# A change to a kernel

A Trainium2 kernel in Tile for eight cores. Each change is traced through the code before it is run; then its result is given, and at the end why.

## The inputs

From the reference program:

~~~python
D_MODEL = 1024
BATCH = 1
SEQ = 2048
DEPTH = 1
N_MEM = 256
MIX_WIDTH = D_MODEL
CONV_WIDTH = MIX_WIDTH // 2
CONV_GROUPS = 8
CONV_K = 3
GLA_HEADS = 4
GLA_DV = (MIX_WIDTH - CONV_WIDTH) // GLA_HEADS
GLA_DK = GLA_DV // 2
GLA_K_TOTAL = GLA_HEADS * GLA_DK
GLA_V_TOTAL = GLA_HEADS * GLA_DV
GLA_LOWRANK = 16
GLA_GATE_NORM = 16.0
GLA_CHUNK = 64
XA_HEADS = 4
XA_HEAD_DIM = D_MODEL // XA_HEADS
D_FF = 4 * D_MODEL
EPS = 1e-6
SPLITS = [CONV_WIDTH, CONV_WIDTH, CONV_WIDTH,
          GLA_K_TOTAL, GLA_K_TOTAL, GLA_V_TOTAL, GLA_V_TOTAL,
          GLA_LOWRANK, GLA_LOWRANK]
W_IN_COLS = int(sum(SPLITS))
kernel_name = "hybrid_conv_gla_memxattn_encoder_block"
_drawn_inputs = setup_float32
def setup_float32(seed: int = 0) -> dict:
    key = jax.random.key(0)
    ks = jax.random.split(key, 24)
    L, D = DEPTH, D_MODEL
    nrm = lambda k, shape, fan_in: jax.random.normal(k, shape, jnp.float32) * (fan_in ** -0.5)
    gain = lambda k, shape: 1.0 + 0.01 * jax.random.normal(k, shape, jnp.float32)
    bias = lambda k, shape: 0.1 * jax.random.normal(k, shape, jnp.float32)
    return {
        "x": jax.random.normal(ks[0], (BATCH, SEQ, D), jnp.float32),
        "mem": jax.random.normal(ks[1], (BATCH, N_MEM, D), jnp.float32),
        "mix_norm": gain(ks[2], (L, D)),
        "w_in": nrm(ks[3], (L, D, W_IN_COLS), D),
        "conv_w": nrm(ks[4], (L, CONV_K, CONV_WIDTH), CONV_K),
        "conv_norm": gain(ks[5], (L, CONV_WIDTH)),
        "w_af": nrm(ks[6], (L, GLA_LOWRANK, GLA_K_TOTAL), GLA_LOWRANK),
        "b_af": bias(ks[7], (L, GLA_K_TOTAL)),
        "w_ab": nrm(ks[8], (L, GLA_LOWRANK, GLA_K_TOTAL), GLA_LOWRANK),
        "b_ab": bias(ks[9], (L, GLA_K_TOTAL)),
        "gla_norm": gain(ks[10], (L, GLA_DV)),
        "w_out": nrm(ks[11], (L, MIX_WIDTH, D), MIX_WIDTH),
        "xa_norm": gain(ks[12], (L, D)),
        "mem_norm": gain(ks[13], (L, D)),
        "w_xq": nrm(ks[14], (L, D, D), D),
        "w_xkv": nrm(ks[15], (L, D, 2 * D), D),
        "w_xo": nrm(ks[16], (L, D, D), D),
        "mlp_norm": gain(ks[17], (L, D)),
        "w_up": nrm(ks[18], (L, D, D_FF), D),
        "w_down": nrm(ks[19], (L, D_FF, D), D_FF),
        "final_norm": gain(ks[20], (D,)),
    }
def setup_float32(seed=0):
    import zlib
    import numpy as np
    out = dict(_drawn_inputs(seed))
    spreads = {}
    factors = {'mix_norm': 4.293,
     'conv_norm': 8.0,
     'b_af': 5.133,
     'b_ab': 4.993,
     'gla_norm': 8.0,
     'xa_norm': 8.0,
     'mem_norm': 8.0,
     'mlp_norm': 7.247,
     'final_norm': 5.925}
    for name, (base, spread) in spreads.items():
        noise = np.random.default_rng([zlib.crc32(name.encode()), seed]).standard_normal(out[name].shape)
        drawn = base * np.exp(spread * noise) if base else spread * noise
        out[name] = __import__('jax').numpy.asarray(drawn.astype(out[name].dtype))
    for name, factor in factors.items():
        out[name] = (out[name] * factor).astype(out[name].dtype)
    return out
def setup_inputs():
    return {k: jnp.asarray(v).astype(jnp.bfloat16) for k, v in setup_float32(0).items()}
~~~

## The kernel

This version passes the check below.

~~~python
import numpy as np
import concourse.bass as bass
import concourse.tile as tile
from concourse import mybir
BF = mybir.dt.bfloat16
F32 = mybir.dt.float32
FH = mybir.dt.float16
AF = mybir.ActivationFunctionType
OP = mybir.AluOpType
AX = mybir.AxisListType
EPS = 1e-6
T = 256
GROUPS = [list(range(8))]
def input_shard_spec():
    return {}
def bcast(ap, n):
    return ap.unsqueeze(len(ap.shape)).to_broadcast(list(ap.shape) + [n])
def kernel(tc, ins, outs):
    nc = tc.nc
    V, S, G, PE = nc.vector, nc.scalar, nc.gpsimd, nc.tensor
    out = outs[0] if isinstance(outs, (list, tuple)) else outs
    pid = nc.partition_id()
    import ml_dtypes
    bf = ml_dtypes.bfloat16
    ident_np = np.eye(128, dtype=bf)
    ones_np = np.ones((128, 128), dtype=bf)
    blk_np = np.kron(np.eye(2), np.ones((64, 64))).astype(bf)
    cb_np = np.concatenate([ident_np, ones_np, blk_np], axis=1)
    sidx = np.arange(128)[:, None]
    cidx = np.arange(128)[None, :]
    mask_np = np.tile((sidx <= cidx).astype(np.uint16), (1, 4))
    rst = np.ones((128, 512), np.float32)
    rst[:, ::128] = 0.0
    rst8 = np.ones((128, 32), np.float32)
    rst8[:, ::8] = 0.0
    cf_np = np.concatenate([rst, rst8], axis=1)
    pm = np.zeros((8, 128, 36), np.float32)
    for r in range(8):
        for j in range(8):
            pm[r, :, 0 + j] = j < r
            pm[r, :, 8 + j] = j < r
            pm[r, :, 16 + j] = j > r
            pm[r, :, 24 + j] = j > r
        pm[r, 0, 32] = r > 0
        pm[r, 1, 32] = r < 7
    t_id = nc.inline_tensor(np.eye(128, dtype=np.float16), name="cid")
    t_cb = nc.inline_tensor(cb_np, name="cbk")
    t_mask = nc.inline_tensor(mask_np, name="cmask")
    t_cf = nc.inline_tensor(cf_np, name="cfk")
    t_pm = nc.inline_tensor(pm, name="cpm")
    x = ins["x"][0]
    mem = ins["mem"][0]
    W = {k: ins[k][0].rearrange("(k p) n -> p k n", p=128)
         for k in ("w_in", "w_out", "w_xq", "w_xkv", "w_xo", "w_up", "w_down")}
    from contextlib import ExitStack
    with ExitStack() as es:
        cst = es.enter_context(tc.tile_pool(name="cst", bufs=1))
        wp = es.enter_context(tc.tile_pool(name="wp", bufs=8))
        big = es.enter_context(tc.tile_pool(name="big", bufs=1))
        wk = es.enter_context(tc.tile_pool(name="wk", bufs=2))
        ps = es.enter_context(tc.tile_pool(name="ps", bufs=8, space=bass.MemoryType.PSUM))
        def psum(shape, dt=F32, name="bank"):
            return ps.tile(shape, dt, tag="bank", name=name)
        xt = big.tile([128, 2, 1024], BF, tag="k4", bufs=8, name="xt")
        xh = big.tile([2, 1024], BF, name="xh")
        for b in range(2):
            nc.sync.dma_start(out=xt[:, b, :], in_=x[bass.ds(pid * 256 + b * 128, 128), :])
        xv = x.rearrange("(r t) d -> r t d", r=8)
        cbk = cst.tile([128, 384], BF, name="cbk")
        S.dma_start(out=cbk[:], in_=t_cb[:])
        idh = cst.tile([128, 128], FH, name="idh")
        S.dma_start(out=idh[:], in_=t_id[:])
        ident, ones, blk1 = cbk[:, 0:128], cbk[:, 128:256], cbk[:, 256:384]
        gb = cst.tile([128, 64], BF, name="gb")
        gf = cst.tile([128, 64], F32, name="gf")
        def colvec(ap1d):
            return ap1d.rearrange("(k p) -> p k", p=128)
        def small(eng, off, n, src):
            with nc.allow_non_contiguous_dma(reason="small parameter vectors"):
                eng.dma_start(out=gb[:, off:off + n], in_=src)
        small(S, 0, 8, colvec(ins["mix_norm"][0]))
        pmt = cst.tile([128, 36], F32, name="pmt")
        G.dma_start(out=xh[0:1, :], in_=xv[bass.ds((pid + 7) % 8, 1), 255, :])
        G.dma_start(out=xh[1:2, :], in_=xv[bass.ds((pid + 1) % 8, 1), 0, :])
        G.dma_start(out=pmt[:], in_=t_pm[bass.ds(pid, 1), :, :].rearrange("a p f -> (a p) f"))
        def wchunk(key, k0, k1, c0, c1, eng=nc.sync):
            n = (k1 - k0) * (c1 - c0)
            t = wp.tile([128, n], BF, tag="w", name="w_" + key)
            v = t[:].rearrange("p (k n) -> p k n", k=k1 - k0)
            eng.dma_start(out=v, in_=W[key][:, k0:k1, c0:c1])
            return v
        wlr = cst.tile([128, 8, 32], BF, name="wlr")
        nc.sync.dma_start(out=wlr[:], in_=W["w_in"][:, :, 3072:3104])
        w_qk = wchunk("w_in", 0, 8, 1536, 2048)
        w_v = wchunk("w_in", 0, 8, 2048, 2560)
        wab = cst.tile([32, 512], BF, name="wab")
        V.memset(wab[:], 0.0)
        S.dma_start(out=wab[0:16, 0:256], in_=ins["w_af"][0])
        S.dma_start(out=wab[16:32, 256:512], in_=ins["w_ab"][0])
        small(S, 8, 2, colvec(ins["b_af"][0]))
        small(S, 10, 2, colvec(ins["b_ab"][0]))
        cfk = cst.tile([128, 544], F32, name="cfk")
        G.dma_start(out=cfk[:], in_=t_cf[:])
        maskt = cst.tile([128, 512], mybir.dt.uint16, name="maskt")
        G.dma_start(out=maskt[:], in_=t_mask[:])
        memt = big.tile([128, 2, 1024], BF, tag="k4", bufs=8, name="memt")
        nc.sync.dma_start(out=memt[:], in_=mem.rearrange("(b p) d -> p b d", p=128))
        wkv = cst.tile([128, 8, 256], BF, name="wkv")
        nc.sync.dma_start(out=wkv[:, :, 0:128], in_=W["w_xkv"][:, :, bass.ds(pid * 128, 128)])
        nc.sync.dma_start(out=wkv[:, :, 128:256], in_=W["w_xkv"][:, :, bass.ds(pid * 128 + 1024, 128)])
        small(G, 12, 8, colvec(ins["mem_norm"][0]))
        small(G, 20, 4, colvec(ins["conv_w"][0, 0]))
        small(G, 24, 4, colvec(ins["conv_w"][0, 1]))
        small(G, 28, 4, colvec(ins["conv_w"][0, 2]))
        small(G, 32, 4, colvec(ins["conv_norm"][0]))
        small(G, 36, 1, colvec(ins["gla_norm"][0]))
        small(G, 37, 8, colvec(ins["xa_norm"][0]))
        small(G, 45, 8, colvec(ins["mlp_norm"][0]))
        gfin = cst.tile([128, 1024], BF, name="gfin")
        G.dma_start(out=gfin[:], in_=ins["final_norm"][:].unsqueeze(0).to_broadcast([128, 1024]))
        w_cc = wchunk("w_in", 0, 8, 512, 1024)
        w_cu = wchunk("w_in", 0, 8, 1024, 1536)
        w_cb = wchunk("w_in", 0, 8, 0, 512)
        w_g = wchunk("w_in", 0, 8, 2560, 3072)
        w_o = [wchunk("w_out", 0, 4, 0, 1024), wchunk("w_out", 4, 8, 0, 1024)]
        w_q2 = [wchunk("w_xq", 0, 8, 512 * i, 512 * i + 512) for i in range(2)]
        w_xo = [wchunk("w_xo", 0, 8, 512 * i, 512 * i + 512) for i in range(2)]
        w_up = [wchunk("w_up", 0, 8, 512 * i, 512 * i + 512) for i in range(8)]
        w_dn = [wchunk("w_down", 4 * i, 4 * i + 4, 0, 1024) for i in range(8)]
        V.tensor_copy(gf[:, 0:12], gb[:, 0:12])
        V.tensor_copy(gf[:, 12:53], gb[:, 12:53])
        g_mix, g_mem, g_conv, g_gla = gf[:, 0:8], gf[:, 12:20], gf[:, 32:36], gf[:, 36:37]
        g_xa, g_mlp = gf[:, 37:45], gf[:, 45:53]
        epst = cst.tile([128, 1], F32, name="epst")
        V.memset(epst[:], EPS)
        def rms_scaled(dst, xap, n, width, mask=None):
            junk = wk.tile([128, 1024], BF, tag="w2k", name="junk", bufs=6)
            ss = wk.tile([128, 1], F32, tag="ss", name="ss")
            S.activation(junk[:n, :width], xap, AF.Square, accum_out=ss[:n])
            S.activation(ss[:n], ss[:n], AF.Ln, scale=1.0 / width, bias=epst[:n])
            r = wk.tile([128, 1], F32, tag="ssr", name="ssr")
            S.activation(r[:n], ss[:n], AF.Exp, scale=-0.5)
            if mask is None:
                V.tensor_scalar(dst, xap, r[:n], None, OP.mult)
            else:
                V.tensor_scalar(dst, xap, r[:n], mask, OP.mult, OP.mult)
        hT = big.tile([128, 8, 258], FH, tag="k4", bufs=8, name="hT")
        def norm_T(xap, dst, g):
            xs = wk.tile([128, 1024], FH, tag="w2k", name="xs", bufs=6)
            rms_scaled(xs[:], xap, 128, 1024)
            p = psum([128, 8, 128], FH)
            for k in range(8):
                PE.transpose(p[:, k, :], xs[:, k * 128:k * 128 + 128], idh[:])
            for h in range(2):
                hs = slice(h * 4, h * 4 + 4)
                V.tensor_tensor(dst[:, hs, :], p[:, hs, :], bcast(g[:, hs], 128), OP.mult)
        for b in range(2):
            norm_T(xt[:, b, :], hT[:, :, 1 + b * 128:129 + b * 128], g_mix)
        xhs = big.tile([2, 1024], FH, name="xhs")
        rms_scaled(xhs[:], xh[:], 2, 1024, mask=pmt[0:2, 32:33])
        p = psum([128, 8, 2], FH)
        for k in range(8):
            PE.transpose(p[:, k, :], xhs[:, k * 128:k * 128 + 128], idh[0:2, 0:2])
        V.tensor_tensor(hT[:, :, 0:258:257], p[:], bcast(g_mix, 2), OP.mult)
        def proj(p_ap, w, c0, n, rhs, nk=8):
            for k in range(nk):
                PE.matmul(p_ap, lhsT=w[:, k, c0:c0 + n], rhs=rhs(k), start=(k == 0), stop=(k == nk - 1))
        own = lambda k: hT[:, k, 1:257]
        plr = psum([32, 256])
        proj(plr[:], wlr, 0, 32, own)
        lr = big.tile([32, 256], BF, name="lr")
        S.copy(lr[:], plr[:])
        gwork = big.tile([128, 16, 256], F32, tag="k16a", name="gwork")
        la = gwork[:, 0:4, :]
        mn = gwork[:, 4:8, :]
        for dd in range(2):
            pz = psum([128, 2, 256])
            for t in range(2):
                PE.matmul(pz[:, t, :], lhsT=wab[:, dd * 256 + t * 128:dd * 256 + t * 128 + 128], rhs=lr[:], start=True, stop=True)
            for t in range(2):
                i = dd * 2 + t
                bias = gf[:, 8 + i:9 + i]
                S.activation(la[:, i, :], pz[:, t, :], AF.Abs, bias=bias)
                V.tensor_scalar(mn[:, i, :], pz[:, t, :], bias, 0.0, OP.add, OP.min)
            sl = slice(dd * 2, dd * 2 + 2)
            S.activation(la[:, sl, :], la[:, sl, :], AF.Exp, scale=-1.0)
            S.activation(la[:, sl, :], la[:, sl, :], AF.Ln, bias=1.0)
            V.tensor_tensor(la[:, sl, :], mn[:, sl, :], la[:, sl, :], OP.subtract)
        pk = psum([128, 2, 256])
        for t in range(2):
            proj(pk[:, t, :], w_qk, 256 + t * 128, 128, own)
        kT = big.tile([128, 2, 256], FH, name="kT")
        S.copy(kT[:], pk[:])
        vt = big.tile([128, 2, 512], FH, name="vt")
        for b in range(2):
            pv = psum([128, 512])
            for k in range(8):
                PE.matmul(pv[:], lhsT=hT[:, k, 1 + b * 128:129 + b * 128], rhs=w_v[:, k, :], start=(k == 0), stop=(k == 7))
            S.copy(vt[:, b, :], pv[:])
        pre = gwork[:, 8:12, :]
        pc = gwork[:, 12:16, :]
        for dd in range(2):
            sl = slice(dd * 2, dd * 2 + 2)
            f2 = lambda t_: t_[:, sl, :].rearrange("p a b -> p (a b)")
            V.tensor_tensor_scan(f2(pre), cfk[:, 0:512], f2(la), 0.0, OP.mult, OP.add)
        pre4 = pre[:].rearrange("p i (b t) -> p (i b) t", b=2)
        pc4 = pc[:].rearrange("p i (b t) -> p (i b) t", b=2)
        la4 = la[:].rearrange("p i (b t) -> p (i b) t", b=2)
        bcm = lambda sl: pre4[:, sl, 63:64].to_broadcast([128, 4, 128])
        V.tensor_tensor(pc4[:, 0:4, :], pre4[:, 0:4, :], bcm(slice(0, 4)), OP.subtract)
        V.tensor_tensor(la4[:, 4:8, :], pre4[:, 4:8, :], la4[:, 4:8, :], OP.subtract)
        V.tensor_tensor(pc4[:, 4:8, :], la4[:, 4:8, :], bcm(slice(4, 8)), OP.subtract)
        ek = big.tile([128, 4, 256], F32, tag="k4", bufs=8, name="ek")
        eq = big.tile([128, 4, 256], F32, tag="k4", bufs=8, name="eq")
        s16 = 1.0 / 16.0
        S.activation(ek[:, 0:2, :], pc[:, 0:2, :], AF.Exp, scale=-s16)
        S.activation(ek[:, 2:4, :], pc[:, 2:4, :], AF.Exp, scale=s16)
        a1 = cst.tile([128, 8], F32, name="a1")
        a2 = cst.tile([128, 8], F32, name="a2")
        dcy = cst.tile([128, 8], F32, name="dcy")
        tmp8 = cst.tile([128, 8], F32, name="tmp8")
        V.tensor_tensor(tmp8[:].unsqueeze(2), pre4[:, :, 127:128], pre4[:, :, 63:64], OP.subtract)
        S.activation(a1[:].unsqueeze(2), pre4[:, :, 63:64], AF.Exp, scale=s16)
        S.activation(a2[:], tmp8[:], AF.Exp, scale=s16)
        V.tensor_tensor(dcy[:], a1[:], a2[:], OP.mult)
        kd = big.tile([128, 4, 256], BF, name="kd")
        for dd in range(2):
            sl = slice(dd * 2, dd * 2 + 2)
            V.tensor_tensor(kd[:, sl, :], kT[:], ek[:, sl, :], OP.mult)
        pq = psum([128, 2, 256])
        for t in range(2):
            proj(pq[:, t, :], w_qk, t * 128, 128, own)
        qT = big.tile([128, 2, 256], FH, name="qT")
        S.activation(qT[:], pq[:], AF.Copy, scale=0.125)
        kdt = big.tile([128, 8, 128], BF, name="kdt")
        pkt = psum([128, 8, 128], BF)
        kd8 = kd[:].rearrange("p i (b t) -> p (i b) t", b=2)
        for i in range(8):
            PE.transpose(pkt[:, i, :], kd8[:, i, :], ident)
        S.copy(kdt[:, 0:4, :], pkt[:, 0:4, :])
        V.tensor_copy(kdt[:, 4:8, :], pkt[:, 4:8, :])
        U = big.tile([128, 8, 128], F32, tag="k4", bufs=8, name="U")
        payf = big.tile([128, 264], F32, name="pay")
        pay = payf[:, 0:256].bitcast(BF)
        logd = payf[:, 256:264]
        for dd in range(2):
            pu = psum([128, 4, 128])
            for j in range(4):
                i = dd * 4 + j
                t, b = j // 2, j % 2
                for e in range(2):
                    h = t * 2 + e
                    PE.matmul(pu[e * 64:e * 64 + 64, j, :], lhsT=kdt[:, i, e * 64:e * 64 + 64],
                              rhs=vt[:, b, h * 128:h * 128 + 128], start=True, stop=True)
            usc = a2 if dd == 0 else a1
            V.tensor_tensor(U[:, dd * 4:dd * 4 + 4, :], pu[:], bcast(usc[:, dd * 4:dd * 4 + 4], 128), OP.mult)
        for dd in range(2):
            for t in range(2):
                i0 = dd * 4 + t * 2
                near, far = (i0, i0 + 1) if dd == 0 else (i0 + 1, i0)
                o = (dd * 2 + t) * 128
                V.scalar_tensor_tensor(pay[:, o:o + 128], U[:, near, :], dcy[:, far:far + 1], U[:, far, :], OP.mult, OP.add)
        V.tensor_tensor(logd[:, 0:4].unsqueeze(2), pre4[:, 0:8:2, 127:128], pre4[:, 1:8:2, 127:128], OP.add)
        V.memset(logd[:, 4:8], 0.0)
        rallf = big.tile([128, 8, 264], F32, tag="k8a", name="rall")
        rall = rallf[:].bitcast(BF)
        with tc.collective(replica_groups=GROUPS, shared_outs=[rallf[:]], sems=1) as cc:
            (recv,) = cc.sems
            inc = cc.remote_dma_broadcast_einops(rallf[:], payf[:], remote_sem=recv, repeat="R p f -> S p R f")
            cc.wait_inc(recv, inc, acquire=[rallf[:]])
        S.activation(eq[:, 0:2, :], pc[:, 0:2, :], AF.Exp, scale=s16)
        S.activation(eq[:, 2:4, :], pc[:, 2:4, :], AF.Exp, scale=-s16)
        qd = big.tile([128, 4, 256], BF, name="qd")
        for dd in range(2):
            sl = slice(dd * 2, dd * 2 + 2)
            V.tensor_tensor(qd[:, sl, :], qT[:], eq[:, sl, :], OP.mult)
        mT = big.tile([128, 8, 256], FH, tag="k4", bufs=8, name="mT")
        for b in range(2):
            norm_T(memt[:, b, :], mT[:, :, b * 128:b * 128 + 128], g_mem)
        kv = big.tile([128, 512], FH, name="kv")
        pkm = psum([128, 512])
        proj(pkm[:, 0:256], wkv, 0, 128, lambda k: mT[:, k, :])
        for b in range(2):
            for k in range(8):
                PE.matmul(pkm[:, 256 + b * 128:384 + b * 128], lhsT=mT[:, k, b * 128:b * 128 + 128], rhs=wkv[:, k, 128:256],
                          start=(k == 0), stop=(k == 7))
        S.copy(kv[:], pkm[:])
        kva = big.tile([128, 8, 512], FH, tag="k8b", name="kva")
        with tc.collective(replica_groups=GROUPS, shared_outs=[kva[:]], sems=1) as cc:
            (recv,) = cc.sems
            inc = cc.remote_dma_broadcast_einops(kva[:], kv[:], remote_sem=recv, repeat="R p f -> S p R f")
            cc.wait_inc(recv, inc, acquire=[kva[:]])
        yT = big.tile([128, 8, 256], FH, tag="k4", bufs=8, name="yT")
        full = lambda k: hT[:, k, :]
        for h in range(2):
            yc = wk.tile([128, 2, 256], F32, tag="w2k", name="yc", bufs=6)
            for t2 in range(2):
                t = h * 2 + t2
                pcu = psum([128, 258])
                proj(pcu[:], w_cu, t * 128, 128, full)
                cu = wk.tile([128, 258], FH, tag="w1k", name="cu", bufs=8)
                S.copy(cu[:], pcu[:])
                pcc = psum([128, 258])
                proj(pcc[:], w_cc, t * 128, 128, full)
                hp = wk.tile([128, 258], F32, tag="w1k", name="hp", bufs=8)
                V.tensor_tensor(hp[:], pcc[:], cu[:], OP.mult)
                acc = wk.tile([128, 256], F32, tag="w1k", name="acc", bufs=8)
                V.tensor_scalar(acc[:], hp[:, 0:256], gf[:, 20 + t:21 + t], None, OP.mult)
                V.scalar_tensor_tensor(acc[:], hp[:, 1:257], gf[:, 24 + t:25 + t], acc[:], OP.mult, OP.add)
                V.scalar_tensor_tensor(acc[:], hp[:, 2:258], gf[:, 28 + t:29 + t], acc[:], OP.mult, OP.add)
                pcb = psum([128, 256])
                proj(pcb[:], w_cb, t * 128, 128, own)
                V.tensor_tensor(yc[:, t2, :], pcb[:], acc[:], OP.mult)
            sq = wk.tile([128, 2, 256], BF, tag="w1k", name="sq", bufs=8)
            S.activation(sq[:], yc[:], AF.Square)
            pss = psum([128, 512])
            PE.matmul(pss[:], lhsT=blk1, rhs=sq[:].rearrange("p a b -> p (a b)"), start=True, stop=True)
            l = wk.tile([128, 2, 256], F32, tag="w2k", name="rl", bufs=6)
            lf = l[:].rearrange("p a b -> p (a b)")
            S.activation(lf, pss[:], AF.Ln, scale=1.0 / 64, bias=epst[:])
            S.activation(lf, lf, AF.Exp, scale=-0.5)
            for t2 in range(2):
                t = h * 2 + t2
                V.scalar_tensor_tensor(yT[:, t, :], yc[:, t2, :], g_conv[:, t:t + 1], l[:, t2, :], OP.mult, OP.mult)
        sg = big.tile([128, 4, 256], FH, name="sg")
        for h in range(2):
            pg = psum([128, 2, 256])
            for t2 in range(2):
                proj(pg[:, t2, :], w_g, (h * 2 + t2) * 128, 128, own)
            S.activation(sg[:, h * 2:h * 2 + 2, :], pg[:], AF.Silu)
        V.tensor_scalar(sg[:], sg[:], g_gla, None, OP.mult)
        po = [psum([128, 2, 2, 128], name=f"po{e}") for e in range(2)]
        for e in range(2):
            sl = slice(e * 64, e * 64 + 64)
            for b in range(2):
                pa = psum([128, 2, 2, 128])
                for dd in range(2):
                    for t in range(2):
                        PE.matmul(pa[:, dd, t, :], lhsT=kd8[sl, dd * 4 + t * 2 + b, :],
                                  rhs=qd[sl, dd * 2 + t, b * 128:b * 128 + 128], start=True, stop=True)
                at = wk.tile([128, 2, 128], FH, tag="w1k", name="at", bufs=8)
                S.copy(at[:], pa[:, 1, :, :])
                V.copy_predicated(at[:].rearrange("p a b -> p (a b)"), maskt[:, 0:256], pa[:, 0, :, :].rearrange("p a b -> p (a b)"))
                for t in range(2):
                    h = t * 2 + e
                    first = b == 0 and t == 0
                    PE.matmul(po[e][:, t, b, :], lhsT=vt[:, b, h * 128:h * 128 + 128], rhs=at[:, t, :],
                              start=first, stop=False, skip_group_check=not first)
        wgt = cst.tile([128, 32], F32, name="wgt")
        lall = cst.tile([128, 32], F32, name="lall")
        incl = cst.tile([128, 32], F32, name="incl")
        ld = rallf[:, :, 256:260]
        lall3 = lall[:].rearrange("p (i j) -> p i j", j=8)
        incl3 = incl[:].rearrange("p (i j) -> p i j", j=8)
        pm3 = pmt[:, 0:32].rearrange("p (i j) -> p i j", j=8)
        V.tensor_tensor(lall3, ld.rearrange("p j i -> p i j"), pm3, OP.mult)
        V.tensor_tensor_scan(incl[:], cfk[:, 512:544], lall[:], 0.0, OP.mult, OP.add)
        V.tensor_tensor(lall3[:, 0:2, :], incl3[:, 0:2, 7:8].to_broadcast([128, 2, 8]), incl3[:, 0:2, :], OP.subtract)
        V.tensor_tensor(lall3[:, 2:4, :], incl3[:, 2:4, :], lall3[:, 2:4, :], OP.subtract)
        S.activation(wgt[:], lall[:], AF.Exp, scale=s16)
        V.tensor_tensor(wgt[:], wgt[:], pmt[:, 0:32], OP.mult)
        Sst = big.tile([128, 4, 128], F32, name="Sst")
        for i in range(4):
            js = range(0, 7) if i < 2 else range(1, 8)
            for n, j in enumerate(js):
                src = rall[:, j, i * 128:i * 128 + 128]
                w = wgt[:, i * 8 + j:i * 8 + j + 1]
                if n == 0:
                    V.tensor_scalar(Sst[:, i, :], src, w, None, OP.mult)
                else:
                    V.scalar_tensor_tensor(Sst[:, i, :], src, w, Sst[:, i, :], OP.mult, OP.add)
        Sb = big.tile([128, 8, 128], BF, name="Sb")
        for i in range(4):
            dd = i // 2
            ssc = a1 if dd == 0 else a2
            n0, n1 = (i * 2, i * 2 + 1) if dd == 0 else (i * 2 + 1, i * 2)
            S.activation(Sb[:, n0, :], Sst[:, i, :], AF.Copy, scale=ssc[:, n0:n0 + 1])
            V.scalar_tensor_tensor(Sst[:, i, :], Sst[:, i, :], dcy[:, n0:n0 + 1], U[:, n0, :], OP.mult, OP.add)
            S.activation(Sb[:, n1, :], Sst[:, i, :], AF.Copy, scale=ssc[:, n1:n1 + 1])
        for e in range(2):
            sl = slice(e * 64, e * 64 + 64)
            for b in range(2):
                for t in range(2):
                    for dd in range(2):
                        PE.matmul(po[e][:, t, b, :], lhsT=Sb[sl, dd * 4 + t * 2 + b, :],
                                  rhs=qd[sl, dd * 2 + t, b * 128:b * 128 + 128], start=False, stop=(dd == 1),
                                  skip_group_check=not (b == 0 and t == 0))
            sq = wk.tile([128, 512], BF, tag="w1k", name="sq", bufs=8)
            pof = po[e][:].rearrange("p t b c -> p (t b c)")
            S.activation(sq[:], pof, AF.Square)
            pss = psum([128, 512])
            PE.matmul(pss[:], lhsT=ones, rhs=sq[:], start=True, stop=True)
            l = wk.tile([128, 512], F32, tag="w2k", name="rl", bufs=6)
            S.activation(l[:], pss[:], AF.Ln, scale=1.0 / 128, bias=epst[:])
            S.activation(l[:], l[:], AF.Exp, scale=-0.5)
            on = wk.tile([128, 2, 256], FH, tag="w1k", name="on", bufs=8)
            V.tensor_tensor(on[:].rearrange("p a b -> p (a b)"), pof, l[:], OP.mult)
            V.tensor_tensor(yT[:, 4 + e:8:2, :], on[:], sg[:, e:4:2, :], OP.mult)
        xx = big.tile([128, 16, 256], F32, tag="k16b", name="xx")
        x1 = xx[:, 0:8, :]
        h2 = big.tile([128, 8, 256], BF, tag="k4", bufs=8, name="h2")
        sq1 = big.tile([128, 8, 256], BF, tag="k4", bufs=8, name="sq1")
        for b in range(2):
            bs = slice(b * 128, b * 128 + 128)
            for h in range(2):
                p = psum([128, 4, 128])
                for m in range(4):
                    mm = h * 4 + m
                    PE.matmul(p[:, m, :], lhsT=xt[:, b, mm * 128:mm * 128 + 128], rhs=ident, start=True, stop=False)
                    for k in range(8):
                        PE.matmul(p[:, m, :], lhsT=w_o[k // 4][:, k % 4, mm * 128:mm * 128 + 128], rhs=yT[:, k, bs],
                                  start=False, stop=(k == 7))
                hs = slice(h * 4, h * 4 + 4)
                V.tensor_tensor(h2[:, hs, bs], p[:], bcast(g_xa[:, hs], 128), OP.mult)
                S.copy(x1[:, hs, bs], p[:])
                S.activation(sq1[:, hs, bs], p[:], AF.Square)
        x2 = xx[:, 8:16, :]
        x2b = big.tile([128, 8, 256], BF, tag="k4", bufs=8, name="x2b")
        h3 = big.tile([128, 8, 256], BF, tag="k4", bufs=8, name="h3")
        sq2 = big.tile([128, 8, 256], BF, tag="k4", bufs=8, name="sq2")
        oT = big.tile([128, 8, 256], BF, tag="k4", bufs=8, name="oT")
        q2 = big.tile([128, 8, 256], BF, tag="k4", bufs=8, name="q2")
        x2t = big.tile([128, 2, 1024], BF, tag="k4", bufs=8, name="x2t")
        r2 = cst.tile([128, 2], F32, name="r2")
        for b in range(2):
            bs = slice(b * 128, b * 128 + 128)
            pst = psum([128, 2])
            for k in range(8):
                PE.matmul(pst[:, 0:1], lhsT=sq1[:, k, bs], rhs=ones[:, 0:1], start=(k == 0), stop=(k == 7))
            rq = wk.tile([128, 1], F32, tag="rq", name="rq")
            S.activation(rq[:], pst[:, 0:1], AF.Ln, scale=1.0 / 1024, bias=epst[:])
            S.activation(rq[:], rq[:], AF.Exp, scale=-0.5)
            V.tensor_scalar(rq[:], rq[:], 1.0 / 16, None, OP.mult)
            for h in range(2):
                p = psum([128, 4, 128])
                for m in range(4):
                    proj(p[:, m, :], w_q2[h], m * 128, 128, lambda k: h2[:, k, bs])
                S.copy(q2[:, h * 4:h * 4 + 4, bs], p[:])
            pr = wk.tile([128, 4, 256], BF, tag="w2k", name="pr", bufs=6)
            mx = wk.tile([128, 4], F32, tag="mx", name="mx")
            sm = wk.tile([128, 4], F32, tag="sm", name="sm")
            for h2_ in range(2):
                p = psum([128, 2, 256])
                for e in range(2):
                    h = h2_ * 2 + e
                    for t in range(2):
                        PE.matmul(p[:, e, :], lhsT=q2[:, h * 2 + t, bs], rhs=kva[:, h * 2 + t, 0:256], start=(t == 0), stop=(t == 1))
                V.tensor_reduce(mx[:, h2_ * 2:h2_ * 2 + 2], p[:], AX.X, OP.max)
                V.tensor_scalar(mx[:, h2_ * 2:h2_ * 2 + 2], mx[:, h2_ * 2:h2_ * 2 + 2], rq[:], -1.0, OP.mult, OP.mult)
                for e in range(2):
                    h = h2_ * 2 + e
                    S.activation(pr[:, h, :], p[:, e, :], AF.Exp, bias=mx[:, h:h + 1], scale=rq[:], accum_out=sm[:, h:h + 1])
            V.reciprocal(sm[:], sm[:])
            for h in range(4):
                V.tensor_scalar(pr[:, h, :], pr[:, h, :], sm[:, h:h + 1], None, OP.mult)
            ppt = psum([128, 8, 128], BF)
            for h in range(4):
                for mt in range(2):
                    PE.transpose(ppt[:, h * 2 + mt, :], pr[:, h, mt * 128:mt * 128 + 128], ident)
            prT = wk.tile([128, 8, 128], BF, tag="w2k", name="prT", bufs=6)
            S.copy(prT[:, 0:4, :], ppt[:, 0:4, :])
            V.tensor_copy(prT[:, 4:8, :], ppt[:, 4:8, :])
            for hh in range(2):
                p = psum([128, 4, 128])
                for m in range(4):
                    j = hh * 4 + m
                    for mt in range(2):
                        PE.matmul(p[:, m, :], lhsT=kva[:, j, 256 + mt * 128:384 + mt * 128], rhs=prT[:, (j // 2) * 2 + mt, :],
                                  start=(mt == 0), stop=(mt == 1))
                S.copy(oT[:, hh * 4:hh * 4 + 4, bs], p[:])
            for h in range(2):
                p = psum([128, 4, 128])
                for m in range(4):
                    proj(p[:, m, :], w_xo[h], m * 128, 128, lambda k: oT[:, k, bs])
                hs = slice(h * 4, h * 4 + 4)
                V.tensor_tensor(x2[:, hs, bs], p[:], x1[:, hs, bs], OP.add)
                V.tensor_tensor(h3[:, hs, bs], x2[:, hs, bs], bcast(g_mlp[:, hs], 128), OP.mult)
                S.copy(x2b[:, hs, bs], x2[:, hs, bs])
                S.activation(sq2[:, hs, bs], x2[:, hs, bs], AF.Square)
        actt = [big.tile([128, 16, 256], BF, tag="k8" + "ab"[i], name=f"act{i}") for i in range(2)]
        def up(c, m, bsl):
            n = len(range(*bsl.indices(256)))
            return n
        for c in range(8):
            for mp in range(2):
                p = psum([128, 2, 256])
                for m in range(2):
                    proj(p[:, m, :], w_up[c], (mp * 2 + m) * 128, 128, lambda k: h3[:, k, :])
                ru = wk.tile([128, 2, 256], BF, tag="w1k", name="ru", bufs=8)
                S.activation(ru[:], p[:], AF.Relu)
                j = c * 4 + mp * 2
                V.tensor_tensor(actt[j // 16][:, j % 16:j % 16 + 2, :], ru[:], ru[:], OP.mult)
            if c == 1:
                for b in range(2):
                    bs = slice(b * 128, b * 128 + 128)
                    pst = psum([128, 2])
                    for k in range(8):
                        PE.matmul(pst[:, 0:1], lhsT=sq2[:, k, bs], rhs=ones[:, 0:1], start=(k == 0), stop=(k == 7))
                    V.tensor_scalar(r2[:, b:b + 1], pst[:, 0:1], 1.0 / 1024, EPS, OP.mult, OP.add)
                    pt = psum([128, 8, 128], BF)
                    for k in range(8):
                        PE.transpose(pt[:, k, :], x2b[:, k, bs], ident)
                    S.copy(x2t[:, b, :], pt[:].rearrange("p a b -> p (a b)"))
                V.reciprocal(r2[:], r2[:])
        fin = big.tile([128, 2, 1024], BF, tag="k4", bufs=8, name="fin")
        gat = [big.tile([128, 8, 1024], BF, tag="k16" + "ab"[b], name=f"gat{b}") for b in range(2)]
        ov = out[0].rearrange("(r b p) d -> b p r d", r=8, b=2)
        for b in range(2):
            bs = slice(b * 128, b * 128 + 128)
            y = [wk.tile([128, 512], F32, tag="w2k", name=f"y{h}", bufs=6) for h in range(2)]
            ss = wk.tile([128, 2], F32, tag="fss", name="fss")
            for h in range(2):
                p = psum([128, 512])
                for k in range(32):
                    PE.matmul(p[:], lhsT=actt[k // 16][:, k % 16, bs], rhs=w_dn[k // 4][:, k % 4, h * 512:h * 512 + 512], start=(k == 0), stop=(k == 31))
                V.scalar_tensor_tensor(y[h][:], p[:], r2[:, b:b + 1], x2t[:, b, h * 512:h * 512 + 512], OP.mult, OP.add)
                jk = wk.tile([128, 512], BF, tag="w1k", name="jk", bufs=8)
                S.activation(jk[:], y[h][:], AF.Square, accum_out=ss[:, h:h + 1])
            rf = wk.tile([128, 1], F32, tag="rf", name="rf")
            V.tensor_tensor(rf[:], ss[:, 0:1], ss[:, 1:2], OP.add)
            S.activation(rf[:], rf[:], AF.Ln, scale=1.0 / 1024, bias=epst[:])
            S.activation(rf[:], rf[:], AF.Exp, scale=-0.5)
            for h in range(2):
                V.scalar_tensor_tensor(fin[:, b, h * 512:h * 512 + 512], y[h][:], rf[:], gfin[:, h * 512:h * 512 + 512], OP.mult, OP.mult)
            with tc.collective(replica_groups=GROUPS, shared_outs=[gat[b][:]], sems=1) as cc:
                (recv,) = cc.sems
                inc = cc.remote_dma_broadcast_einops(gat[b][:], fin[:, b, :], remote_sem=recv, repeat="R p f -> S p R f")
                cc.wait_inc(recv, inc, acquire=[gat[b][:]])
            nc.sync.dma_start(out=ov[b], in_=gat[b][:])
~~~

## The check

Each version is built for the chip and then run in the instruction-level simulator with its race detector on. The run must end, and the outputs must be finite and agree with the reference within bounds. A version can fail by a data race, a semaphore race, a deadlock, NaN or inf, wrong values, a read of memory that it has not written, or a refusal by the build. The simulator fills memory that was never written with NaN and refuses most reads of bytes that still belong to an earlier tile. Tile gives a tile its slot at its first write; tiles of one tag take their slots in the order in which the code first writes them, while other ready work may be reordered; a deadlock over slots is found when the kernel is built.

## Change 1, to the kernel above

~~~diff
--- before.py
+++ after.py
@@ -2,6 +2,7 @@
 import concourse.bass as bass
 import concourse.tile as tile
 from concourse import mybir
+from concourse.libnrt import PhysicalAddress, get_dma_mask_from_physical, logical_to_physical_core_id
 BF = mybir.dt.bfloat16
 F32 = mybir.dt.float32
 FH = mybir.dt.float16
@@ -10,6 +11,7 @@
 AX = mybir.AxisListType
 EPS = 1e-6
 T = 256
+NENG = 8
 GROUPS = [list(range(8))]
 def input_shard_spec():
     return {}
@@ -28,12 +30,7 @@
     cb_np = np.concatenate([ident_np, ones_np, blk_np], axis=1)
     sidx = np.arange(128)[:, None]
     cidx = np.arange(128)[None, :]
-    mask_np = np.tile((sidx <= cidx).astype(np.uint16), (1, 4))
-    rst = np.ones((128, 512), np.float32)
-    rst[:, ::128] = 0.0
-    rst8 = np.ones((128, 32), np.float32)
-    rst8[:, ::8] = 0.0
-    cf_np = np.concatenate([rst, rst8], axis=1)
+    mask_np = np.tile((sidx <= cidx).astype(np.uint16), (1, 2))
     pm = np.zeros((8, 128, 36), np.float32)
     for r in range(8):
         for j in range(8):
@@ -46,7 +43,6 @@
     t_id = nc.inline_tensor(np.eye(128, dtype=np.float16), name="cid")
     t_cb = nc.inline_tensor(cb_np, name="cbk")
     t_mask = nc.inline_tensor(mask_np, name="cmask")
-    t_cf = nc.inline_tensor(cf_np, name="cfk")
     t_pm = nc.inline_tensor(pm, name="cpm")
     x = ins["x"][0]
     mem = ins["mem"][0]
@@ -61,28 +57,39 @@
         ps = es.enter_context(tc.tile_pool(name="ps", bufs=8, space=bass.MemoryType.PSUM))
         def psum(shape, dt=F32, name="bank"):
             return ps.tile(shape, dt, tag="bank", name=name)
+        S.preload_act_table_set("natural_log_exp_and_others")
         xt = big.tile([128, 2, 1024], BF, tag="k4", bufs=8, name="xt")
         xh = big.tile([2, 1024], BF, name="xh")
         for b in range(2):
             nc.sync.dma_start(out=xt[:, b, :], in_=x[bass.ds(pid * 256 + b * 128, 128), :])
         xv = x.rearrange("(r t) d -> r t d", r=8)
+        idh = cst.tile([128, 128], FH, name="idh")
+        S.dma_start(out=idh[:], in_=t_id[:])
+        prow = cst.tile([12, 128], BF, name="prow")
+        prow2 = cst.tile([41, 128], BF, name="prow2")
+        def rows(ap1d):
+            return ap1d.rearrange("(k p) -> k p", p=128)
+        S.dma_start(out=prow[0:8, :], in_=rows(ins["mix_norm"][0]))
+        S.dma_start(out=prow[8:10, :], in_=rows(ins["b_af"][0]))
+        S.dma_start(out=prow[10:12, :], in_=rows(ins["b_ab"][0]))
         cbk = cst.tile([128, 384], BF, name="cbk")
         S.dma_start(out=cbk[:], in_=t_cb[:])
-        idh = cst.tile([128, 128], FH, name="idh")
-        S.dma_start(out=idh[:], in_=t_id[:])
         ident, ones, blk1 = cbk[:, 0:128], cbk[:, 128:256], cbk[:, 256:384]
-        gb = cst.tile([128, 64], BF, name="gb")
-        gf = cst.tile([128, 64], F32, name="gf")
-        def colvec(ap1d):
-            return ap1d.rearrange("(k p) -> p k", p=128)
-        def small(eng, off, n, src):
-            with nc.allow_non_contiguous_dma(reason="small parameter vectors"):
-                eng.dma_start(out=gb[:, off:off + n], in_=src)
-        small(S, 0, 8, colvec(ins["mix_norm"][0]))
+        wab = cst.tile([32, 512], BF, name="wab")
+        V.memset(wab[:], 0.0)
+        S.dma_start(out=wab[0:16, 0:256], in_=ins["w_af"][0])
+        S.dma_start(out=wab[16:32, 256:512], in_=ins["w_ab"][0])
         pmt = cst.tile([128, 36], F32, name="pmt")
         G.dma_start(out=xh[0:1, :], in_=xv[bass.ds((pid + 7) % 8, 1), 255, :])
         G.dma_start(out=xh[1:2, :], in_=xv[bass.ds((pid + 1) % 8, 1), 0, :])
         G.dma_start(out=pmt[:], in_=t_pm[bass.ds(pid, 1), :, :].rearrange("a p f -> (a p) f"))
+        off = 0
+        for nm, n in (("mem_norm", 8), ("conv_w", 12), ("conv_norm", 4), ("gla_norm", 1), ("xa_norm", 8), ("mlp_norm", 8)):
+            src = ins[nm][0]
+            if nm == "conv_w":
+                src = src.rearrange("j d -> (j d)")
+            G.dma_start(out=prow2[off:off + n, :], in_=rows(src))
+            off += n
         def wchunk(key, k0, k1, c0, c1, eng=nc.sync):
             n = (k1 - k0) * (c1 - c0)
             t = wp.tile([128, n], BF, tag="w", name="w_" + key)
@@ -93,42 +100,35 @@
         nc.sync.dma_start(out=wlr[:], in_=W["w_in"][:, :, 3072:3104])
         w_qk = wchunk("w_in", 0, 8, 1536, 2048)
         w_v = wchunk("w_in", 0, 8, 2048, 2560)
-        wab = cst.tile([32, 512], BF, name="wab")
-        V.memset(wab[:], 0.0)
-        S.dma_start(out=wab[0:16, 0:256], in_=ins["w_af"][0])
-        S.dma_start(out=wab[16:32, 256:512], in_=ins["w_ab"][0])
-        small(S, 8, 2, colvec(ins["b_af"][0]))
-        small(S, 10, 2, colvec(ins["b_ab"][0]))
         cfk = cst.tile([128, 544], F32, name="cfk")
-        G.dma_start(out=cfk[:], in_=t_cf[:])
-        maskt = cst.tile([128, 512], mybir.dt.uint16, name="maskt")
+        V.memset(cfk[:], 1.0)
+        V.memset(cfk[:, 0:512:128], 0.0)
+        V.memset(cfk[:, 512:544:8], 0.0)
+        maskt = cst.tile([128, 256], mybir.dt.uint16, name="maskt")
         G.dma_start(out=maskt[:], in_=t_mask[:])
+        w_cc = wchunk("w_in", 0, 8, 512, 1024)
+        w_cu = wchunk("w_in", 0, 8, 1024, 1536)
         memt = big.tile([128, 2, 1024], BF, tag="k4", bufs=8, name="memt")
         nc.sync.dma_start(out=memt[:], in_=mem.rearrange("(b p) d -> p b d", p=128))
         wkv = cst.tile([128, 8, 256], BF, name="wkv")
         nc.sync.dma_start(out=wkv[:, :, 0:128], in_=W["w_xkv"][:, :, bass.ds(pid * 128, 128)])
         nc.sync.dma_start(out=wkv[:, :, 128:256], in_=W["w_xkv"][:, :, bass.ds(pid * 128 + 1024, 128)])
-        small(G, 12, 8, colvec(ins["mem_norm"][0]))
-        small(G, 20, 4, colvec(ins["conv_w"][0, 0]))
-        small(G, 24, 4, colvec(ins["conv_w"][0, 1]))
-        small(G, 28, 4, colvec(ins["conv_w"][0, 2]))
-        small(G, 32, 4, colvec(ins["conv_norm"][0]))
-        small(G, 36, 1, colvec(ins["gla_norm"][0]))
-        small(G, 37, 8, colvec(ins["xa_norm"][0]))
-        small(G, 45, 8, colvec(ins["mlp_norm"][0]))
-        gfin = cst.tile([128, 1024], BF, name="gfin")
-        G.dma_start(out=gfin[:], in_=ins["final_norm"][:].unsqueeze(0).to_broadcast([128, 1024]))
-        w_cc = wchunk("w_in", 0, 8, 512, 1024)
-        w_cu = wchunk("w_in", 0, 8, 1024, 1536)
         w_cb = wchunk("w_in", 0, 8, 0, 512)
         w_g = wchunk("w_in", 0, 8, 2560, 3072)
         w_o = [wchunk("w_out", 0, 4, 0, 1024), wchunk("w_out", 4, 8, 0, 1024)]
+        gfin = cst.tile([128, 1024], BF, name="gfin")
+        nc.sync.dma_start(out=gfin[:], in_=ins["final_norm"][:].unsqueeze(0).to_broadcast([128, 1024]))
         w_q2 = [wchunk("w_xq", 0, 8, 512 * i, 512 * i + 512) for i in range(2)]
         w_xo = [wchunk("w_xo", 0, 8, 512 * i, 512 * i + 512) for i in range(2)]
         w_up = [wchunk("w_up", 0, 8, 512 * i, 512 * i + 512) for i in range(8)]
         w_dn = [wchunk("w_down", 4 * i, 4 * i + 4, 0, 1024) for i in range(8)]
-        V.tensor_copy(gf[:, 0:12], gb[:, 0:12])
-        V.tensor_copy(gf[:, 12:53], gb[:, 12:53])
+        gf = cst.tile([128, 64], F32, name="gf")
+        pp = psum([128, 12], BF)
+        PE.transpose(pp[:], prow[:], ident[0:12, 0:12])
+        V.tensor_copy(gf[:, 0:12], pp[:])
+        pp = psum([128, 42], BF)
+        PE.transpose(pp[:, 0:41], prow2[:], ident[0:41, 0:41])
+        V.tensor_copy(gf[:, 12:53], pp[:, 0:41])
         g_mix, g_mem, g_conv, g_gla = gf[:, 0:8], gf[:, 12:20], gf[:, 32:36], gf[:, 36:37]
         g_xa, g_mlp = gf[:, 37:45], gf[:, 45:53]
         epst = cst.tile([128, 1], F32, name="epst")
@@ -505,6 +505,20 @@
         fin = big.tile([128, 2, 1024], BF, tag="k4", bufs=8, name="fin")
         gat = [big.tile([128, 8, 1024], BF, tag="k16" + "ab"[b], name=f"gat{b}") for b in range(2)]
         ov = out[0].rearrange("(r b p) d -> b p r d", r=8, b=2)
+        cc = es.enter_context(tc.collective(replica_groups=GROUPS, shared_outs=[gat[0][:], gat[1][:]], sems=2))
+        def gather(b):
+            for arm in tc.SwitchCoreId([mybir.EngineType.Pool, mybir.EngineType.SP], n=512):
+                me = arm.logical % 8
+                dst = logical_to_physical_core_id(arm.logical % 128 - me, arm.node_id_4, trn_type="TRN2")
+                pa = PhysicalAddress.from_phys(dst)
+                free = get_dma_mask_from_physical(arm.pa.phys, dst)
+                eng = [e for e in range(16) if free >> e & 1][:NENG]
+                assert len(eng) == NENG, (arm, free)
+                cc.remote_dma(gat[b][:, me, :], fin[:, b, :], remote_sem=cc.sems[b], pid=pa.pnc, routing_id=pa.rid,
+                              dma_engine_mask=sum(1 << e for e in eng))
+                if me == 0:
+                    cc.wait_inc(cc.sems[b], 8 * NENG, acquire=[gat[b][:]])
+                    nc.sync.dma_start(out=ov[b], in_=gat[b][:])
         for b in range(2):
             bs = slice(b * 128, b * 128 + 128)
             y = [wk.tile([128, 512], F32, tag="w2k", name=f"y{h}", bufs=6) for h in range(2)]
@@ -522,8 +536,4 @@
             S.activation(rf[:], rf[:], AF.Exp, scale=-0.5)
             for h in range(2):
                 V.scalar_tensor_tensor(fin[:, b, h * 512:h * 512 + 512], y[h][:], rf[:], gfin[:, h * 512:h * 512 + 512], OP.mult, OP.mult)
-            with tc.collective(replica_groups=GROUPS, shared_outs=[gat[b][:]], sems=1) as cc:
-                (recv,) = cc.sems
-                inc = cc.remote_dma_broadcast_einops(gat[b][:], fin[:, b, :], remote_sem=recv, repeat="R p f -> S p R f")
-                cc.wait_inc(recv, inc, acquire=[gat[b][:]])
-            nc.sync.dma_start(out=ov[b], in_=gat[b][:])
+            gather(b)
~~~

### Trace

1. The hunks in order.
   - Imports add `PhysicalAddress`, `get_dma_mask_from_physical` and `logical_to_physical_core_id`; `NENG = 8` is new.
   - `mask_np` shrinks to 256 columns; `cf_np` and `t_cf` go.
   - `S.preload_act_table_set(...)` is added on ScalarE.
   - `idh` loads before `cbk`. New tiles `prow` [12,128] and `prow2` [41,128] in BF replace `gb` and `small`.
   - The `wab` block moves earlier.
   - `cfk` comes from three `V.memset`; `maskt` becomes [128,256].
   - `w_cc` and `w_cu` are issued before `memt` and `wkv`; `gfin` moves to the sync queue after `w_o`.
   - `gf` comes from two PE transposes through two tiles of tag `bank`.
   - The two end collectives become one, entered into `es`, with `sems=2` and `gather(b)` over `tc.SwitchCoreId`.

2. Mask and scan constants. `maskt` is read only as `maskt[:, 0:256]`, and the new array is 2 × 128 = 256 columns, so this read stays inside. `cfk` is read at 0:512 and 512:544. `V.memset(cfk[:], 1.0)` fills 544; `0:512:128` zeroes 0, 128, 256, 384; `512:544:8` zeroes 512, 520, 528, 536. These are the removed arrays' values. The three memsets overlap on one engine, and Tile tracks write-after-write through its access history. Closed.

3. Who writes each row of `prow`? Rows 0:8 come from `mix_norm` (1024/128 = 8), 8:10 from `b_af` (256/128 = 2), 10:12 from `b_ab`. All 12 are written before `PE.transpose(pp[:], prow[:], ident[0:12, 0:12])`. The output column is the row number, so `gf[:, 8 + i]` finds `b_af` at i = 0, 1 and `b_ab` at i = 2, 3, as its reader wants.

4. `prow2`: `off` runs 0, 8, 20, 24, 25, 33 and ends at 41, which is the tile's height. Adding 12 gives `mem_norm` 12:20, `conv_w` 20:32, `conv_norm` 32:36, `gla_norm` 36, `xa_norm` 37:45, `mlp_norm` 45:53. Those are the slices of `g_mem`, `g_conv`, `g_gla`, `g_xa`, `g_mlp`. For `conv_w`, "j d -> (j d)" then rows of 128 gives row j·4 + t: tap 0 at 20 + t, tap 1 at 24 + t, tap 2 at 28 + t, matching `gf[:, 20 + t:21 + t]`, `gf[:, 24 + t...` and `gf[:, 28 + t...`. Each row is 128 contiguous elements, so the non-contiguous permission is no longer needed.

5. Are the transposes legal? Input BF with K = 12 or 41 from partition 0, BF identity, BF output in PSUM, at most 84 bytes per partition in one bank. The Trainium skill's PSUM page says a two-byte transpose writes two slots as one word, and that an odd count zeroes the half-word after the last element. With 41 outputs, slot 41 is zeroed; `pp` is 42 wide, so that slot lies in the tile, and the copy reads only 0:41. The first transpose has 12, an even count. VectorE may read BF from PSUM and writes `gf` in SBUF as F32. `gf[:, 53:64]` has no reader.

6. Does the extra use of tag `bank` lock? The two tiles come first of all; each waits only for loads and is released by one copy. `prow2` loads on the Pool queue have nothing ahead that depends on PE. Eight slots exist, and later tiles rotate behind. No cycle.

7. Reordered loads. The first writes under tag `w` stay `w_qk, w_v, w_cc, w_cu, w_cb, w_g, w_o0, w_o1`: eight slots, same order. `w_q2[0]` is ninth and must wait until one of these eight is released. Is `gfin` or `memt` stuck behind it on the sync queue? Both are written before `w_q2`, so neither needs that wait. The `k4` order still begins `xt, memt, hT`. Constant-pool change: minus 128 for `gb`, minus 512 for `maskt`, plus 256 + 256 for the two row tiles, so there is no growth.

8. Table preload: the named set holds both exp and ln, by the Trainium skill's ScalarE page. A later Silu needs another set, and a pass puts a load before any activation that needs one. The preload touches no tile.

9. The gather on core r. `me = r`; `dst` is the physical id of logical r − r = 0 within the group. The source `fin[:, b, :]` is [128,1024] BF and the destination `gat[b][:, me, :]` is [128,1024] BF on core 0. First trip r = 0: a send to itself into row 0. Middle trip r = 4: row 4. Last trip r = 7: row 7. Eight disjoint rows cover `gat[b]`, and `ov[b]` maps row r to tokens r·256 + b·128, as before.

10. Semaphore count. The old form waited on an `inc` returned by the builder; now the value is `8 * NENG` = 64. Eight senders with eight engines in `dma_engine_mask` give 64 if each masked engine adds one. That agrees with the Trainium skill's DMA page, where each participating engine's last descriptor adds one after its data lands. Could b = 0 and b = 1 meet one wait? `cc.sems[0]` and `cc.sems[1]` are distinct, and each is waited on once at its full total, so no partial sum can stand for another. The remote form's exact increment is not printed.

11. Does `nc.sync.dma_start(out=ov[b], in_=gat[b][:])` follow the landing? It comes after `wait_inc(..., acquire=[gat[b][:]])` in the same arm, and the tile dependency carries the order to SP. `fin[:, 1, :]` is written while `fin[:, 0, :]` may still be leaving: different bytes. Cores 1 to 7 never read `gat`.

12. Slots of `gat` with the collective entered early. `gat[0]` follows `gwork` in `k16a`, and `gat[1]` follows `xx` in `k16b`. The last reads of `xx` are `h3`, `x2b`, `sq2`, before the MLP; those of `gwork` are earlier. Neither read needs anything from the gather. Core 0 waits for eight senders, senders wait at most for readiness, and none waits on a later step of core 0. No cycle. `cc` is pushed last on `es`, so it closes before the pools.

13. Arms. Pool and SP are the engines listed, and the arms use only those two by name (`nc.sync`) or through `cc`. The `assert len(eng) == NENG` needs at least eight free engines for every arm's route; the mask's contents are left out. Likewise left out is whether any output but core 0's is compared, since cores 1 to 7 no longer write `out`. No printed line refutes either.

14. Weighing. The parameter path, constants, slots and waits all close. The riskiest access is core 0's read of `gat[b]`, closed by `cc.wait_inc(cc.sems[b], 8 * NENG, acquire=[gat[b][:]])`. What remains open is the builder's acceptance of the per-arm engine masks, then unwritten outputs on seven cores. With no fault found in the printed lines, the forecast is a pass.

Verdict before the run: it passes the check (chance of passing: 69 in 100).

### Result

The version passed the check.

## Why change 1 passed

A near version deadlocked:

~~~text
concourse.bass_interp.DeadlockException: Deadlock detected!
 Core 3 deadlocked waiting for Sem103 (collective_2_88), sem=0 is_ge 64 in instruction I-7716
 Core 3 deadlocked waiting for Sem97 (barrier_Pool_Activation_PE_DVE_SP_release), sem=0 is_ge 1 in instruction I-5577
 C
~~~

From that version to this one:

~~~diff
--- before.py
+++ after.py
@@ -506,17 +506,18 @@
         gat = [big.tile([128, 8, 1024], BF, tag="k16" + "ab"[b], name=f"gat{b}") for b in range(2)]
         ov = out[0].rearrange("(r b p) d -> b p r d", r=8, b=2)
+        cc = es.enter_context(tc.collective(replica_groups=GROUPS, shared_outs=[gat[0][:], gat[1][:]], sems=2))
         def gather(b):
-            with tc.collective(replica_groups=GROUPS, shared_outs=[gat[b][:]], sems=1) as cc:
-                (recv,) = cc.sems
-                for arm in tc.SwitchCoreId([mybir.EngineType.Pool], n=512):
-                    me = arm.logical % 8
-                    dst = logical_to_physical_core_id(arm.logical - me, arm.node_id_4, trn_type="TRN2")
-                    pa = PhysicalAddress.from_phys(dst)
-                    free = get_dma_mask_from_physical(arm.pa.phys, dst)
-                    eng = [e for e in range(16) if free >> e & 1][:NENG]
-                    assert len(eng) == NENG, (arm, free)
-                    cc.remote_dma(gat[b][:, me, :], fin[:, b, :], remote_sem=recv, pid=pa.pnc, routing_id=pa.rid,
-                                  dma_engine_mask=sum(1 << e for e in eng))
-                cc.wait_inc(recv, 8 * NENG, acquire=[gat[b][:]])
+            for arm in tc.SwitchCoreId([mybir.EngineType.Pool, mybir.EngineType.SP], n=512):
+                me = arm.logical % 8
+                dst = logical_to_physical_core_id(arm.logical % 128 - me, arm.node_id_4, trn_type="TRN2")
+                pa = PhysicalAddress.from_phys(dst)
+                free = get_dma_mask_from_physical(arm.pa.phys, dst)
+                eng = [e for e in range(16) if free >> e & 1][:NENG]
+                assert len(eng) == NENG, (arm, free)
+                cc.remote_dma(gat[b][:, me, :], fin[:, b, :], remote_sem=cc.sems[b], pid=pa.pnc, routing_id=pa.rid,
+                              dma_engine_mask=sum(1 << e for e in eng))
+                if me == 0:
+                    cc.wait_inc(cc.sems[b], 8 * NENG, acquire=[gat[b][:]])
+                    nc.sync.dma_start(out=ov[b], in_=gat[b][:])
         for b in range(2):
             bs = slice(b * 128, b * 128 + 128)
@@ -537,3 +538,2 @@
                 V.scalar_tensor_tensor(fin[:, b, h * 512:h * 512 + 512], y[h][:], rf[:], gfin[:, h * 512:h * 512 + 512], OP.mult, OP.mult)
             gather(b)
-            nc.sync.dma_start(out=ov[b], in_=gat[b][:])
~~~

The place where this could most easily have broken is the announced count. Every send targets the group's core 0: `dst = logical_to_physical_core_id(arm.logical % 128 - me, ...)`. So the sends raise only core 0's `cc.sems[b]`, by 8 × 8 = 64 for each b.

The near version put `cc.wait_inc(recv, 8 * NENG, acquire=[gat[b][:]])` after the switch, on all eight cores, and the store of `ov[b]` after it. On core 3 nothing arrives, and the message says so: `Sem103 (collective_2_88), sem=0 is_ge 64`. The second line, a barrier release at 0, is likely a consequence.

`wait_inc` as called here itself executes nothing; it declares a gain. Later uses of `gat[b]` wait for it, and every announced count is also waited for at the kernel's end. So a core must announce only what it will receive. That rule comes from the tools' settled behaviour and agrees with the message.

In this version `if me == 0:` guards both the announcement and the store, inside the arm. Core 0 announces 64 and receives 64; cores 1 to 7 announce nothing and read no `gat`. The store inside the arm waits for that arm's count. Separate semaphores for b = 0 and b = 1 keep the two totals apart.

The trace in hindsight. The forecast was right. Steps 9 and 10 decided it: all eight rows go to core 0, and 8 × 8 = 64 is met there. Step 11 names the acquire but never says that `if me == 0:` keeps the other seven cores from announcing 64, which is the line the near version lacked. Step 12 holds that no sender waits on a later step of core 0, yet leaves the end-of-kernel wait unexamined.

Steps 10 and 13 rested on left-out matters: the increment per masked engine, the free-engine masks, and whether seven unwritten outputs are compared. The pass settles all three for the check; no run on a chip is shown.

To carry over. When a push to all cores becomes a send to one core, check on each core that it announces only the count its own semaphore will receive, and that the dependent read sits in the same arm.
